# A change to a kernel

A Trainium2 kernel in Tile. Each change is traced through the code before it is run; then its result is given, and at the end why.

## The inputs

From the reference program:

~~~python
D_MODEL = 2048
BATCH = 1
SEQ = 256
DEPTH = 1
GLA_HEADS = 4
GLA_KEY_DIM = D_MODEL // 2
GLA_VALUE_DIM = D_MODEL
GLA_HEAD_K = GLA_KEY_DIM // GLA_HEADS
GLA_HEAD_V = GLA_VALUE_DIM // GLA_HEADS
GK_RANK = 16
GATE_LOGIT_NORMALIZER = 16.0
CHUNK = 64
CONV_WIDTH = D_MODEL
CONV_K = 3
FFN_HIDDEN = ((8 * D_MODEL + 3 * 256 - 1) // (3 * 256)) * 256
EPS = 1e-6
IN_SPLITS = [
    GLA_KEY_DIM,
    GLA_KEY_DIM,
    GLA_VALUE_DIM,
    GLA_VALUE_DIM,
    GK_RANK,
    CONV_WIDTH,
    CONV_WIDTH,
    CONV_WIDTH,
    D_MODEL,
    D_MODEL,
]
IN_COLS = int(sum(IN_SPLITS))
SPLIT_IDX = [int(i) for i in np.cumsum(IN_SPLITS)[:-1]]
kernel_name = "hybrid_gla_shortconv_gated_merge"
_drawn_inputs = setup_inputs
def setup_inputs(seed: int = 0) -> dict:
    key = jax.random.key(seed)
    ks = jax.random.split(key, 12)
    f32 = jnp.float32
    nrm = lambda k, shape, scale: jax.random.normal(k, shape, f32) * scale
    return {
        "x": nrm(ks[0], (BATCH, SEQ, D_MODEL), 1.0),
        "mix_norm_w": 1.0 + nrm(ks[1], (DEPTH, D_MODEL), 0.02),
        "w_in": nrm(ks[2], (DEPTH, D_MODEL, IN_COLS), D_MODEL ** -0.5),
        "w_gk_up": nrm(ks[3], (DEPTH, GK_RANK, GLA_KEY_DIM), GK_RANK ** -0.5),
        "b_gk_up": nrm(ks[4], (DEPTH, GLA_KEY_DIM), 0.1),
        "gla_norm_w": 1.0 + nrm(ks[5], (DEPTH, GLA_HEAD_V), 0.02),
        "conv_w": nrm(ks[6], (DEPTH, CONV_K, CONV_WIDTH), CONV_K ** -0.5),
        "w_out": nrm(ks[7], (DEPTH, D_MODEL, D_MODEL), D_MODEL ** -0.5),
        "ffn_norm_w": 1.0 + nrm(ks[8], (DEPTH, D_MODEL), 0.02),
        "w_gate_up": nrm(ks[9], (DEPTH, D_MODEL, 2 * FFN_HIDDEN), D_MODEL ** -0.5),
        "w_down": nrm(ks[10], (DEPTH, FFN_HIDDEN, D_MODEL), FFN_HIDDEN ** -0.5),
        "final_norm_w": 1.0 + nrm(ks[11], (D_MODEL,), 0.02),
    }
def setup_inputs(seed=0):
    import zlib
    import numpy as np
    out = dict(_drawn_inputs(seed))
    spreads = {}
    factors = {'b_gk_up': 4.433, 'gla_norm_w': 8.0, 'ffn_norm_w': 4.424, 'final_norm_w': 2.909}
    for name, (base, spread) in spreads.items():
        noise = np.random.default_rng([zlib.crc32(name.encode()), seed]).standard_normal(out[name].shape)
        drawn = base * np.exp(spread * noise) if base else spread * noise
        out[name] = __import__('jax').numpy.asarray(drawn.astype(out[name].dtype))
    for name, factor in factors.items():
        out[name] = (out[name] * factor).astype(out[name].dtype)
    return out
~~~

## The kernel

This version passes the check below. Parts that the changes do not touch are left out, as marked.

~~~python
from contextlib import ExitStack
import concourse.bass as bass
import concourse.tile as tile
from concourse import mybir
from concourse._compat import with_exitstack
from concourse.masks import make_identity
F32 = mybir.dt.float32
F32R = mybir.dt.float32r
I8 = mybir.dt.int8
AF = mybir.ActivationFunctionType
ALU = mybir.AluOpType
AX = mybir.AxisListType
P = 128
T = 256
NT = T // P
D = 2048
KC = D // P
H = 4
DK = 256
DV = 512
C = 64
NCH = T // C
# ... lines 23 to 26 left out
PIECE = 1024
# ... lines 28 to 31 left out
GK0 = 6144
GB0 = 6160
GC0 = 8208
XC0 = 10256
MA0 = 12304
MB0 = 14352
def plan():
    groups = []
    def w_in(key, c0, n):
        groups.append((key, "w_in", 0, KC, c0, n))
    for i in range(H):
        w_in(f"k{i}", K0 + i * 256, 256)
        w_in(f"q{i}", Q0 + i * 256, 256)
        w_in(f"v{i}", V0 + i * 512, 512)
    for i in range(4):
        for name, c0 in (("gc", GC0), ("xc", XC0), ("gb", GB0), ("g", G0), ("ma", MA0), ("mb", MB0)):
# ... lines 48 to 65 stand in the diff
        n = PIECE // w
# ... lines 67 to 112 stand in the diff
        count["tick"] += 1
        due = [p for p in pending if p[0] <= count["tick"]]
# ... lines 115 to 120 stand in the diff
        return ready.pop((key, k0))
    def used(n=1):
        count["used"] += n
        for _ in range(n):
            tick()
    def mm3(ps, sh, sl, mh, ml, first, last):
# ... lines 127 to 144 stand in the diff
        hi, lo, n = piece
        for k in range(n):
            kk = k0 + k
            for m in range(2):
# ... lines 149 to 155 stand in the diff
                if each and key == keys[0]:
                    each(k0)
                used()
# ... lines 159 to 176 stand in the diff
    xh = aT.tile([P, KC, T], F32R, tag="ah", name="xh")
    xl = aT.tile([P, KC, T], F32R, tag="al", name="xl")
    def start(xs, a, b):
        nc.sync.dma_start(xs[:, 0:b - a, :], xt[:, a * T:b * T].rearrange("p (k t) -> p k t", t=T))
        if a == 0:
            nc.sync.dma_start(cols, cols_in)
        for j in range(b - a):
            k = a + j
            nc.scalar.activation(xh[:, k, :], xs[:, j, :], AF.Copy, scale=mixc[:, k:k + 1])
            nc.vector.scalar_tensor_tensor(out=xl[:, k, :], in0=xs[:, j, :], scalar=mixc[:, k:k + 1],
                                           in1=xh[:, k, :].bitcast(F32), op0=ALU.mult, op1=ALU.subtract)
    def split_gkw():
        nc.sync.dma_start(gkr, gkw_in.rearrange("p (k r) -> p k r", r=RANK))
        nc.scalar.copy(gw[:, :, 0:RANK], gkr)
        nc.vector.tensor_tensor(out=gw[:, :, RANK:2 * RANK], in0=gkr, in1=gw[:, :, 0:RANK].bitcast(F32),
                                op=ALU.subtract)
    h = res.tile([P, NT, D], F32, name="h")
    xv = x.rearrange("(t p) d -> p t d", p=P)
    xs0 = wraw.tile([P, 4, T], F32, tag="raw", name="xs")
    hooks[(0, 0)] = lambda: start(xs0, 0, 2)
    hooks[(0, 2)] = lambda: start(xs0[:, 2:4, :], 2, 4)
    hooks[(1, 0)] = split_gkw
    for q in range(1, 4):
        hooks[(2 * q, 0)] = lambda q=q: start(wraw.tile([P, 4, T], F32, tag="raw", name="xs"), 4 * q, 4 * q + 4)
    def square_sum(src, acc):
        junk = junk_pool.tile([P, 512], F32, tag="junk", name="junk")
        nc.scalar.activation(junk[:, :src.shape[-1]], src, AF.Square, accum_out=acc)
# ... lines 204 to 229 stand in the diff
            nc.tensor.matmul(gk_ps, lhsT=gw[:, k, :], rhs=xh[:, k, :], start=False, stop=k == KC - 1)
    ident = const.tile([P, P], F32, name="ident")
# ... lines 232 to 243 stand in the diff
    gks = gpool.tile([96, T], F32R, tag="gks", name="gks")
    def load_h(j):
        nc.sync.dma_start(h[:, :, j * 512:(j + 1) * 512], xv[:, :, j * 512:(j + 1) * 512])
    def load_rest():
        nc.sync.dma_start(gku, gku_in)
        nc.sync.dma_start(gnb, gnw.to_broadcast([P, DV]))
    def make_constants():
# ... lines 251 to 257 stand in the diff
            nc.vector.tensor_copy(mask[:, t, :], maskf)
        nc.gpsimd.memset(restart, 1.0)
        nc.gpsimd.memset(restart.rearrange("p (n c) -> p n c", c=C)[:, :, 0:1], 0.0)
    def x_squares(j):
        for t in range(NT):
            square_sum(h[:, t, j * 512:(j + 1) * 512], ssx4[:, t, j:j + 1])
    def x_rstd():
# ... lines 265 to 271 stand in the diff
            nc.tensor.matmul(rb_ps[:, t * P:(t + 1) * P], lhsT=spread, rhs=ident, start=True, stop=True)
        nc.vector.tensor_copy(rb, rb_ps)
    def split_up():
        nc.scalar.copy(gus, gku)
        nc.vector.tensor_tensor(out=gus[64:96, :], in0=gku[64:96, :], in1=gus[64:96, :].bitcast(F32),
                                op=ALU.subtract)
    later(3, make_constants)
    for j in range(4):
        later(H_AT[j], lambda j=j: load_h(j))
        later(SQ_AT[j], lambda j=j: x_squares(j))
    later(6, load_rest)
    later(9, split_up)
    later(11, x_rstd)
    later(12, spread_rstd)
    first = mm_cols(["k0", "q0"], xh, xl, gk_chunks)
    def split_low():
        nc.vector.tensor_tensor(out=gkl, in0=gk_ps[0:32, :], in1=rb[0:32, :], op=ALU.mult)
        nc.scalar.copy(gks[0:32, :], gkl)
        nc.vector.tensor_tensor(out=gks[32:64, :], in0=gkl, in1=gks[0:32, :].bitcast(F32), op=ALU.subtract)
        nc.scalar.copy(gks[64:96, :], gkl)
# ... lines 292 to 298 stand in the diff
            m = m0 + j
            nc.scalar.activation(za[:, m, :], zp[:, j, :], AF.Abs, bias=bgk[:, m:m + 1])
            nc.vector.tensor_scalar(out=zm[:, m, :], in0=zp[:, j, :], scalar1=bgk[:, m:m + 1], scalar2=0.0,
                                    op0=ALU.add, op1=ALU.min)
    bc = gpool.tile([P, NM, T], F32, tag="bc", name="bc")
    eq = gpool.tile([P, NM, T], F32, tag="eq", name="eq")
    ek = gpool.tile([P, NM, T], F32, tag="ek", name="ek")
    exk = gpool.tile([P, NM, P], F32, tag="exk", name="exk")
    exq = gpool.tile([P, NM, P], F32, tag="exq", name="exq")
    inv = 1.0 / 16.0
    def ch(n):
        return bc[:, :, n * C:(n + 1) * C]
    def last(n):
        return bc[:, :, (n + 1) * C - 1:(n + 1) * C].to_broadcast([P, NM, C])
    def log_decay():
        nc.scalar.activation(za, za, AF.Ln)
        nc.vector.tensor_tensor(out=zm, in0=zm, in1=za, op=ALU.add)
    def sum_decay(m0):
        for m in range(m0, m0 + 4):
            nc.vector.tensor_tensor_scan(out=bc[:, m, :], data0=restart, data1=zm[:, m, :],
                                         initial=0.0, op0=ALU.mult, op1=ALU.add)
    def tables_within():
        for n in (0, 2):
            nc.vector.tensor_tensor(out=eq[:, :, n * C:(n + 1) * C], in0=ch(n), in1=last(n), op=ALU.subtract)
            nc.vector.tensor_copy(eq[:, :, (n + 1) * C:(n + 2) * C], ch(n + 1))
        nc.scalar.activation(ek, eq, AF.Exp, scale=-inv)
    def tables_across():
        nc.gpsimd.tensor_tensor(out=exk[:, :, 0:C], in0=last(0), in1=ch(0), op=ALU.subtract)
        nc.gpsimd.tensor_tensor(out=exk[:, :, 0:C], in0=exk[:, :, 0:C], in1=last(1), op=ALU.add)
        nc.gpsimd.tensor_tensor(out=exk[:, :, C:P], in0=last(1), in1=ch(1), op=ALU.subtract)
        nc.gpsimd.tensor_copy(exq[:, :, 0:C], ch(2))
        nc.gpsimd.tensor_tensor(out=exq[:, :, C:P], in0=ch(3), in1=last(2), op=ALU.add)
        nc.scalar.activation(exk, exk, AF.Exp, scale=inv)
        nc.scalar.activation(exq, exq, AF.Exp, scale=inv)
    def at(tick, fn):
        later(tick - count["tick"], fn)
    at(13, split_low)
    for i in range(4):
        at(14 + i // 2, lambda i=i: decay_logits(2 * i))
    at(17, lambda: nc.scalar.activation(za, za, AF.Sigmoid))
    at(19, log_decay)
    at(20, lambda: sum_decay(0))
    at(21, lambda: sum_decay(4))
    at(22, tables_within)
    at(23, lambda: nc.scalar.activation(eq, eq, AF.Exp, scale=inv))
    at(25, tables_across)
    def decayed(i, kr, qr):
        ms = slice(2 * i, 2 * i + 2)
        for e, r in ((eq, qr), (ek, kr), (exq, qr[:, :, P:T]), (exk, kr[:, :, 0:P])):
# ... lines 348 to 354 stand in the diff
            for j, m in enumerate(ms):
                nc.tensor.matmul(ps[:, t, :], lhsT=ek[:, m, ts], rhs=eq[:, m, ts], start=j == 0, stop=j == 1)
        for j, m in enumerate(ms):
            nc.tensor.matmul(ps[:, 2, :], lhsT=exk[:, m, :], rhs=exq[:, m, :], start=j == 0, stop=j == 1)
        raw = gpool.tile([P, 3, P], F32, tag="scr", name="scr")
        nc.gpsimd.memset(raw[:, 0:2, :], 0.0)
        nc.vector.copy_predicated(out=raw[:, 0:2, :], mask=mask, data=ps[:, 0:2, :])
        nc.scalar.copy(raw[:, 2, :], ps[:, 2, :])
        sh = gpool.tile([P, 3, P], F32R, tag="sch", name="sch", bufs=2)
        nc.scalar.copy(sh, raw)
# ... lines 365 to 376 stand in the diff
        for t in range(NT):
            nc.scalar.copy(o[:, t, hs], ps[t])
            square_sum(o[:, t, hs], sso[:, t, i:i + 1])
    for i in range(H):
        kps, qps = first if i == 0 else mm_cols([f"k{i}"], xh, xl) + mm_cols([f"q{i}"], xh, xl)
        kr = gpool.tile([P, 2, T], F32, tag="kr", name="kr", bufs=2)
        qr = gpool.tile([P, 2, T], F32, tag="qr", name="qr", bufs=2)
        def scale_rows(kps=kps, qps=qps, kr=kr, qr=qr):
            for j in range(2):
                nc.vector.tensor_tensor(out=kr[:, j, :], in0=kps[j], in1=rb, op=ALU.mult)
                nc.vector.scalar_tensor_tensor(out=qr[:, j, :], in0=qps[j], scalar=DK ** -0.5, in1=rb,
                                               op0=ALU.mult, op1=ALU.mult)
        if i == 0:
            at(13, scale_rows)
        else:
            scale_rows()
        now = count["tick"]
        at(max(now + 1, 27 + i), lambda i=i, kr=kr, qr=qr: decayed(i, kr, qr))
        at(max(now + 3, 29 + i), lambda i=i: scores(i))
        vps = mm_tok(f"v{i}", KC, 512, xh, xl)
        vh = gpool.tile([P, NT, DV], F32R, tag="vh", name="vh")
        vl = gpool.tile([P, NT, DV], F32R, tag="vl", name="vl")
        for t in range(NT):
            nc.scalar.activation(vh[:, t, :], vps[t], AF.Copy, scale=r1[:, t:t + 1])
            nc.vector.scalar_tensor_tensor(out=vl[:, t, :], in0=vps[t], scalar=r1[:, t:t + 1],
                                           in1=vh[:, t, :].bitcast(F32), op0=ALU.mult, op1=ALU.subtract)
        at(max(count["tick"] + 1, 31), lambda i=i, vh=vh, vl=vl: attend(i, vh, vl))
    ro = const.tile([P, NT, H], F32, name="ro")
    later(3, lambda: rstd_of(sso, DV, ro))
    mh = ml = ew = None
    def conv(i, u, cv):
        cs = slice(i * 512, (i + 1) * 512)
        taps = ew.tile([P, 3, 512], F32, tag="taps", name="taps")
        nc.scalar.dma_start(taps, conv_w[:, :, cs].to_broadcast([P, 3, 512]))
        u1 = ew.tile([P, NT, 512], F32, tag="u1", name="u1")
        u2 = ew.tile([P, NT, 512], F32, tag="u2", name="u2")
        nc.gpsimd.memset(u1[0:1, 0, :], 0.0)
        nc.gpsimd.memset(u2[0:2, 0, :], 0.0)
        nc.scalar.dma_start(u1[1:113, :, :], u[0:112, :, :])
        nc.scalar.dma_start(u1[113:128, :, :], u[112:127, :, :])
        nc.scalar.dma_start(u1[0:1, 1, :], u[127:128, 0, :])
        nc.scalar.dma_start(u2[2:114, :, :], u[0:112, :, :])
        nc.scalar.dma_start(u2[114:128, :, :], u[112:126, :, :])
        nc.scalar.dma_start(u2[0:2, 1, :], u[126:128, 0, :])
        def taps_of(j):
            return taps[:, j:j + 1, :].to_broadcast([P, NT, 512])
        nc.vector.tensor_tensor(out=u2, in0=u2, in1=taps_of(0), op=ALU.mult)
        nc.vector.tensor_tensor(out=u1, in0=u1, in1=taps_of(1), op=ALU.mult)
        nc.vector.tensor_tensor(out=u1, in0=u1, in1=u2, op=ALU.add)
        nc.vector.tensor_tensor(out=cv, in0=u, in1=taps_of(2), op=ALU.mult)
        nc.vector.tensor_tensor(out=cv, in0=cv, in1=u1, op=ALU.add)
    for i in range(4):
        cs = slice(i * 512, (i + 1) * 512)
# ... lines 430 to 438 stand in the diff
        xc = mm_tok(f"xc{i}", KC, 512, xh, xl)
        for t in range(NT):
            nc.vector.scalar_tensor_tensor(out=u[:, t, :], in0=xc[t], scalar=r1[:, t:t + 1], in1=u[:, t, :],
                                           op0=ALU.mult, op1=ALU.mult)
        yb = ew.tile([P, NT, 512], F32, tag="yb", name="yb")
        later(1, lambda i=i, u=u, yb=yb: conv(i, u, yb))
        gb = mm_tok(f"gb{i}", KC, 512, xh, xl)
        for t in range(NT):
            nc.vector.scalar_tensor_tensor(out=yb[:, t, :], in0=gb[t], scalar=r1[:, t:t + 1], in1=yb[:, t, :],
                                           op0=ALU.mult, op1=ALU.mult)
        g = mm_tok(f"g{i}", KC, 512, xh, xl)
        ya = ew.tile([P, NT, 512], F32, tag="ya", name="ya")
        on = ew.tile([P, NT, 512], F32, tag="u2", name="on")
        for t in range(NT):
            nc.scalar.activation(ya[:, t, :], g[t], AF.Sigmoid, scale=r1[:, t:t + 1])
            nc.vector.scalar_tensor_tensor(out=ya[:, t, :], in0=g[t], scalar=r1[:, t:t + 1], in1=ya[:, t, :],
                                           op0=ALU.mult, op1=ALU.mult)
            nc.vector.scalar_tensor_tensor(out=on[:, t, :], in0=o[:, t, cs], scalar=ro[:, t, i:i + 1], in1=gnb,
                                           op0=ALU.mult, op1=ALU.mult)
        nc.vector.tensor_tensor(out=ya, in0=ya, in1=on, op=ALU.mult)
        ma = mm_tok(f"ma{i}", KC, 512, xh, xl)
        for t in range(NT):
            nc.scalar.activation(on[:, t, :], ma[t], AF.Sigmoid, scale=r1[:, t:t + 1])
        nc.vector.tensor_tensor(out=ya, in0=ya, in1=on, op=ALU.mult)
        mb = mm_tok(f"mb{i}", KC, 512, xh, xl)
        sb = ew.tile([P, NT, 512], F32, tag="u1", name="sb")
        for t in range(NT):
            nc.scalar.activation(sb[:, t, :], mb[t], AF.Sigmoid, scale=r1[:, t:t + 1])
            nc.vector.tensor_tensor(out=sb[:, t, :], in0=sb[:, t, :], in1=yb[:, t, :], op=ALU.mult)
            nc.vector.tensor_tensor(out=sb[:, t, :], in0=sb[:, t, :], in1=ya[:, t, :], op=ALU.add)
            later(2, lambda i=i, t=t, sb=sb: transpose_block(sb[:, t, :], t, mh, ml, 4 * i))
# ... lines 470 to 502 stand in the diff
        nc.scalar.dma_start(ov[:, t, 512:1024], h[:, t, 512:1024])
        nc.vector.scalar_tensor_tensor(out=h[:, t, c0:], in0=h[:, t, c0:], scalar=r3, in1=finb[:, c0:],
# ... lines 505 to 556 stand in the diff
_OUTS = [((256, 2048), "float32")]
def _layout(inputs):
    import numpy as np
    f = {k: np.asarray(v)[0] for k, v in inputs.items() if k != "final_norm_w"}
    x = np.ascontiguousarray(f["x"])
    arrays = {
        "x": x,
        "xt": x.T.reshape(KC, P, T).transpose(1, 0, 2).reshape(P, KC * T),
        "cols": np.concatenate(
            [f["mix_norm_w"].reshape(KC, P).T, f["b_gk_up"].reshape(NM, P).T, f["ffn_norm_w"].reshape(KC, P).T], axis=1
        ),
        "gkw": f["w_in"][:, GK0:GK0 + RANK].reshape(KC, P, RANK).transpose(1, 0, 2).reshape(P, KC * RANK),
        "gku": np.concatenate([f["w_gk_up"]] * 6, axis=0),
        "gnw": f["gla_norm_w"].reshape(1, DV),
        "conv_w": f["conv_w"].reshape(1, 3, D),
        "finw": np.asarray(inputs["final_norm_w"]).reshape(1, D),
    }
    sources = {"w_in": f["w_in"], "w_out": f["w_out"], "w_gu": f["w_gate_up"], "w_dn": f["w_down"]}
    pieces = piece_list()
    for mat, w in sources.items():
        mine = [p for p in pieces if p[1] == mat]
        packed = np.empty((len(mine), P, PIECE), w.dtype)
        for j, (_, _, r0, _, n, c0, width) in enumerate(mine):
            block = w[r0:r0 + n * P, c0:c0 + width].reshape(n, P, width).transpose(1, 0, 2)
            packed[j] = block.reshape(P, PIECE)
        arrays[mat] = packed
    return {k: np.ascontiguousarray(a) for k, a in arrays.items()}
def kernel(**inputs):
# ... lines 585 to 591 left out
    for name, a in _layout(inputs).items():
        arrays[f"in_{name}_dram"] = a
        args.append(nc.dram_tensor(f"in_{name}_dram", a.shape, _mybir.dt.from_np(a.dtype), kind="ExternalInput").ap())
    for i, (shape, dtype) in enumerate(_OUTS):
        dt = _mybir.dt.from_np(_np.dtype(dtype))
        args.append(nc.dram_tensor(f"out_{i}_dram", shape, dt, kind="ExternalOutput").ap())
# ... lines 598 to 601 left out
~~~

## The check

Each version is built for the chip and then run in the instruction-level simulator with its race detector on. The run must end, and the outputs must be finite and agree with the reference within bounds. A version can fail by a data race, a semaphore race, a deadlock, NaN or inf, wrong values, a read of memory that it has not written, or a refusal by the build. The simulator fills memory that was never written with NaN and refuses most reads of bytes that still belong to an earlier tile. Tile gives a tile its slot at its first write; tiles of one tag take their slots in the order in which the code first writes them, while other ready work may be reordered; a deadlock over slots is found when the kernel is built.

## Change 1, to the kernel above

~~~diff
--- before.py
+++ after.py
@@ -48,18 +48,17 @@
             w_in(f"{name}{i}", c0 + i * 512, 512)
     for n in range(4):
         groups.append((f"wo{n}", "w_out", 0, KC, n * 512, 512))
-    for half, (f0, f1) in enumerate(HALVES):
+    for p, (f0, f1) in enumerate(PARTS):
         for f in range(f0, f1):
             groups.append((f"fg{f}", "w_gu", 0, KC, f * 512, 512))
             groups.append((f"fu{f}", "w_gu", 0, KC, FF + f * 512, 512))
-        for n, (c0, w) in enumerate(DOWN[half]):
-            groups.append((f"dn{half}_{n}", "w_dn", f0 * 512, (f1 - f0) * 4, c0, w))
+        for n, (c0, w) in enumerate(DOWN[p]):
+            groups.append((f"dn{p}_{n}", "w_dn", f0 * 512, (f1 - f0) * 4, c0, w))
     return groups
-HALVES = ((0, 6), (6, 11))
-DOWN = (
-    ((0, 512), (512, 512), (1024, 512), (1536, 512)),
-    ((0, 512), (512, 512), (1024, 512), (1536, 256), (1792, 256)),
-)
+PARTS = ((0, 4), (4, 8), (8, 11))
+WHOLE = ((0, 512), (512, 512), (1024, 512), (1536, 512))
+DOWN = (WHOLE, WHOLE, ((0, 512), (512, 512), (1024, 512), (1536, 256), (1792, 256)))
+SEVEN = (0, 2, 4, 6, 8, 10)
 def piece_list():
     out = []
     for key, mat, r0, nk, c0, w in plan():
@@ -67,46 +66,124 @@
         out.append([(key, mat, r0 + k * P, k, min(n, nk - k), c0, w) for k in range(0, nk, n)])
     first = [p for pair in zip(out[0], out[1]) for p in pair]
     return first + [p for g in out[2:] for p in g]
+def seven_list(f):
+    sums = [(f"s{f}", (what, q)) for q in range(4) for what in ("11", "t1", "t3", "t2", "t4")]
+    return sums + [(f"s{f}", (what, q)) for q in range(4) for what in ("21", "22")]
+def eight_list(f):
+    return [(f"{m}{f}", k) for m in ("fg", "fu") for k in range(0, KC, 2)]
+def merged(part):
+    f0, f1 = PARTS[part]
+    sevens = [e for f in range(f0, f1) if f in SEVEN for e in seven_list(f)]
+    eights = [e for f in range(f0, f1) if f not in SEVEN for e in eight_list(f)]
+    total, at = 0, []
+    for e in sevens:
+        total += 2 if e[1][0][0] == "t" else 1
+        at.append(total)
+    places = [(a / total, 0, n, e) for n, (a, e) in enumerate(zip(at, sevens))] if sevens else []
+    places += [((n + 0.9) / len(eights), 1, n, e) for n, e in enumerate(eights)]
+    return [e for _, _, _, e in sorted(places)]
+def down_list(part):
+    f0, f1 = PARTS[part]
+    ends = {}
+    for i, (key, _) in enumerate(merged(part)):
+        ends[int(key.lstrip("sfgu"))] = i
+    fs = sorted(ends, key=ends.get)
+    def of(n, f):
+        step = PIECE // DOWN[part][n][1]
+        return [(f"dn{part}_{n}", k) for k in range(4 * (f - f0), 4 * (f - f0) + 4, step)]
+    out = [e for f in fs for n in (0, 1) for e in of(n, f)]
+    return out + [e for n in range(2, len(DOWN[part])) for f in fs for e in of(n, f)]
+def stream_list():
+    pieces = [(p[0], p[3]) for p in piece_list()]
+    out = [e for e in pieces if e[0][:2] not in ("fg", "fu", "dn")]
+    for part in range(len(PARTS)):
+        out += merged(part)
+        out += down_list(part)
+    return out
 @with_exitstack
 def block_kernel(ctx, tc, x, xt, cols_in, gkw_in, gku_in, gnw, conv_w, finw, w_in, w_out, w_gu, w_dn, out):
     nc = tc.nc
     mats = {"w_in": w_in, "w_out": w_out, "w_gu": w_gu, "w_dn": w_dn}
     const = ctx.enter_context(tc.tile_pool(name="const", bufs=1))
     res = ctx.enter_context(tc.tile_pool(name="res", bufs=1))
-    wraw = ctx.enter_context(tc.tile_pool(name="wraw", bufs=6))
-    whi = ctx.enter_context(tc.tile_pool(name="whi", bufs=6))
-    wlo = ctx.enter_context(tc.tile_pool(name="wlo", bufs=6))
+    wraw = ctx.enter_context(tc.tile_pool(name="wraw", bufs=5))
+    whi = ctx.enter_context(tc.tile_pool(name="whi", bufs=5))
+    wlo = ctx.enter_context(tc.tile_pool(name="wlo", bufs=5))
     junk_pool = ctx.enter_context(tc.tile_pool(name="junk", bufs=1))
     small = ctx.enter_context(tc.tile_pool(name="small", bufs=2))
     aT = ctx.enter_context(tc.tile_pool(name="aT", bufs=1))
-    pmm = ctx.enter_context(tc.tile_pool(name="pmm", bufs=6, space=bass.MemoryType.PSUM))
-    pax = ctx.enter_context(tc.tile_pool(name="pax", bufs=2, space=bass.MemoryType.PSUM))
-    LOOK = 5
-    stream = piece_list()
-    at_matrix = {}
+    psum = ctx.enter_context(tc.tile_pool(name="psum", bufs=1, space=bass.MemoryType.PSUM))
+    turn = {"b": 0, "ax": 0}
+    def bank(shape, name, tag=None):
+        if tag is None:
+            tag = f"b{turn['b'] % 6}"
+            turn["b"] += 1
+        return psum.tile(shape, F32, tag=tag, name=name)
+    def aux(shape, name):
+        turn["ax"] += 1
+        return bank(shape, name, f"ax{turn['ax'] % 2}")
+    LOOK = 4
+    stream = stream_list()
+    index, rows = {}, {}
+    for key, mat, _, k0, n, _, w in piece_list():
+        index[(key, k0)] = (mat, rows.get(mat, 0), n, w)
+        rows[mat] = rows.get(mat, 0) + 1
     ready = {}
     hooks = {}
     count = {"loaded": 0, "used": 0, "tick": 0}
     pending = []
+    held = {}
+    def fetch(key, k0, pool=wraw, tag="raw"):
+        mat, j, n, w = index[(key, k0)]
+        raw = pool.tile([P, n, w], F32, tag=tag, name=tag)
+        nc.sync.dma_start(raw, mats[mat][j].rearrange("p (k c) -> p k c", c=w))
+        return raw
+    def split_tiles(n, w):
+        return (whi.tile([P, n, w], F32R, tag="hi", name="hi"), wlo.tile([P, n, w], F32R, tag="lo", name="lo"), n)
+    def split(raw, piece, a=0, b=None):
+        hi, lo, n = piece
+        ks = slice(a, b or n)
+        nc.scalar.copy(hi[:, ks, :], raw[:, ks, :])
+        nc.vector.tensor_tensor(out=lo[:, ks, :], in0=raw[:, ks, :], in1=hi[:, ks, :].bitcast(F32), op=ALU.subtract)
+    def sum_of(key, what, q):
+        fg, fu = key.replace("s", "fg"), key.replace("s", "fu")
+        if what == "21":
+            return fetch(fg, 4 * q + 2)
+        if what == "22":
+            return fetch(fu, 4 * q + 2)
+        if what == "11":
+            held["y"] = fetch(fg, 4 * q, dpool, "y")
+            return held["y"]
+        y = held["y"]
+        if what == "t1":
+            held["x"] = fetch(fu, 4 * q, dpool, "x")
+            raw = wraw.tile([P, 2, 512], F32, tag="raw", name="raw")
+            nc.vector.tensor_tensor(out=raw, in0=y, in1=held["x"], op=ALU.add)
+            return raw
+        other = y if what == "t2" else fetch(fu if what == "t3" else fg, 4 * q + 2)
+        x = held["x"]
+        nc.vector.tensor_tensor(out=x, in0=x, in1=other, op=ALU.add)
+        return x
     def load_piece():
         i = count["loaded"]
         count["loaded"] += 1
-        key, mat, _, k0, n, _, w = stream[i]
-        j = at_matrix.get(mat, 0)
-        at_matrix[mat] = j + 1
-        raw = wraw.tile([P, n, w], F32, tag="raw", name="raw")
-        hi = whi.tile([P, n, w], F32R, tag="hi", name="hi")
-        lo = wlo.tile([P, n, w], F32R, tag="lo", name="lo")
-        step = n // 2 if i == 0 else n
-        for a in range(0, n, step):
-            b = a + step
-            if (i, a) in hooks:
-                hooks.pop((i, a))()
-            nc.sync.dma_start(raw[:, a:b, :], mats[mat][j, :, a * w:b * w].rearrange("p (k c) -> p k c", c=w))
-            nc.scalar.copy(hi[:, a:b, :], raw[:, a:b, :])
-            nc.vector.tensor_tensor(out=lo[:, a:b, :], in0=raw[:, a:b, :], in1=hi[:, a:b, :].bitcast(F32),
-                                    op=ALU.subtract)
-        ready[(key, k0)] = (hi, lo, n)
+        key, k0 = stream[i]
+        if isinstance(k0, tuple):
+            raw = sum_of(key, *k0)
+            piece = split_tiles(2, 512)
+            split(raw, piece)
+        else:
+            mat, j, n, w = index[(key, k0)]
+            raw = wraw.tile([P, n, w], F32, tag="raw", name="raw")
+            piece = split_tiles(n, w)
+            step = n // 2 if i == 0 else n
+            for a in range(0, n, step):
+                b = a + step
+                if (i, a) in hooks:
+                    hooks.pop((i, a))()
+                nc.sync.dma_start(raw[:, a:b, :], mats[mat][j, :, a * w:b * w].rearrange("p (k c) -> p k c", c=w))
+                split(raw, piece, a, b)
+        ready[(key, k0)] = piece
     def later(delay, fn):
         pending.append((count["tick"] + delay, fn))
     def tick():
@@ -115,6 +192,14 @@
         for p in due:
             pending.remove(p)
             p[1]()
+        if spaced and spaced[0][0] <= count["tick"] and count["tick"] >= count["free"]:
+            spaced.pop(0)[1]()
+            count["free"] = count["tick"] + count["gap"]
+    spaced = []
+    count["free"] = 0
+    count["gap"] = 2
+    def one_at_a_time(delay, fn):
+        spaced.append((count["tick"] + delay, fn))
     def take(key, k0):
         while count["loaded"] < len(stream) and count["loaded"] <= count["used"] + LOOK:
             load_piece()
@@ -127,18 +212,18 @@
         nc.tensor.matmul(ps, lhsT=sh, rhs=ml, start=first, stop=False)
         nc.tensor.matmul(ps, lhsT=sl, rhs=mh, start=False, stop=False)
         nc.tensor.matmul(ps, lhsT=sh, rhs=mh, start=False, stop=last)
-    def tok_piece(ps, t, piece, k0, nk, ah, al):
+    def tok_piece(ps, t, piece, k0, first, last, ah, al):
         hi, lo, n = piece
         ts = slice(t * P, (t + 1) * P)
         for k in range(n):
             kk = k0 + k
-            mm3(ps, ah[:, kk, ts], al[:, kk, ts], hi[:, k, :], lo[:, k, :], kk == 0, kk == nk - 1)
+            mm3(ps, ah[:, kk, ts], al[:, kk, ts], hi[:, k, :], lo[:, k, :], first and k == 0, last and k == n - 1)
     def mm_tok(key, nk, w, ah, al):
-        ps = [pmm.tile([P, w], F32, tag="mm", name=f"{key}_{t}") for t in range(NT)]
+        ps = [bank([P, w], f"{key}_{t}") for t in range(NT)]
         for k0 in range(0, nk, PIECE // w):
             piece = take(key, k0)
             for t in range(NT):
-                tok_piece(ps[t], t, piece, k0, nk, ah, al)
+                tok_piece(ps[t], t, piece, k0, k0 == 0, k0 + piece[2] == nk, ah, al)
             used()
         return ps
     def col_piece(ps, piece, k0, ah, al):
@@ -149,7 +234,7 @@
                 ms = slice(m * P, (m + 1) * P)
                 mm3(ps[m], hi[:, k, ms], lo[:, k, ms], ah[:, kk, :], al[:, kk, :], kk == 0, kk == KC - 1)
     def mm_cols(keys, ah, al, each=None):
-        ps = {key: [pmm.tile([P, T], F32, tag="mm", name=f"{key}_{m}") for m in range(2)] for key in keys}
+        ps = {key: [bank([P, T], f"{key}_{m}") for m in range(2)] for key in keys}
         for k0 in range(0, KC, 4):
             for key in keys:
                 col_piece(ps[key], take(key, k0), k0, ah, al)
@@ -159,18 +244,18 @@
         return [ps[key] for key in keys]
     cols = const.tile([P, 40], F32, name="cols")
     mixc, bgk, ffc = cols[:, 0:16], cols[:, 16:24], cols[:, 24:40]
-    warm = const.tile([P, 512], mybir.dt.bfloat16, name="warm")
+    mix = ExitStack()
+    mpool = ctx.enter_context(tc.tile_pool(name="mpool", bufs=1))
+    gla = ExitStack()
+    gpool = gla.enter_context(tc.tile_pool(name="gpool", bufs=1))
+    warm = gpool.tile([P, 512], mybir.dt.bfloat16, name="warm")
     nc.vector.memset(warm, 0.0)
     spare = const.tile([P, 2], F32, name="spare")
     nc.vector.memset(spare, 0.0)
     nc.scalar.copy(spare[:, 1:2], spare[:, 0:1])
-    warm_ps = pax.tile([P, 512], F32, tag="ax", name="warm_ps")
+    warm_ps = aux([P, 512], "warm_ps")
     for i in range(WARM):
         nc.tensor.matmul(warm_ps, lhsT=warm[:, :P], rhs=warm, start=True, stop=True)
-    mix = ExitStack()
-    mpool = mix.enter_context(tc.tile_pool(name="mpool", bufs=1))
-    gla = ExitStack()
-    gpool = gla.enter_context(tc.tile_pool(name="gpool", bufs=1))
     gw = gpool.tile([P, KC, P], F32R, tag="bc", name="gw")
     nc.gpsimd.memset(gw.bitcast(F32)[:, :, 32:P], 0.0)
     gkr = gpool.tile([P, KC, RANK], F32, tag="gkr", name="gkr")
@@ -204,26 +289,37 @@
     def rstd_of(ss, n, r):
         nc.scalar.activation(r, ss, AF.Sqrt, bias=eps, scale=1.0 / n)
         nc.vector.reciprocal(r, r)
-    def transpose_gain(c0, hi, lo):
-        ps = pax.tile([P, 2, T], F32, tag="ax", name="tr")
-        for j in range(2):
-            for t in range(NT):
-                nc.tensor.transpose(out=ps[:, j, t * P:(t + 1) * P],
-                                    in_=h[:, t, (c0 + j) * P:(c0 + j + 1) * P], identity=ident)
-        for j in range(2):
-            c = c0 + j
-            nc.scalar.activation(hi[:, c, :], ps[:, j, :], AF.Copy, scale=ffc[:, c:c + 1])
-            nc.vector.scalar_tensor_tensor(out=lo[:, c, :], in0=ps[:, j, :], scalar=ffc[:, c:c + 1],
-                                           in1=hi[:, c, :].bitcast(F32), op0=ALU.mult, op1=ALU.subtract)
-    def transpose_block(src, t, hi, lo, c0):
-        ps = pax.tile([P, 4, P], F32, tag="ax", name="trb")
+    def transpose_gain(q, hi, lo, shi, slo):
+        raw = dpool.tile([P, 4, T], F32, tag="sg7", name="hraw")
+        for m in range(2):
+            ps = aux([P, 2, T], "tr")
+            for j in range(2):
+                for t in range(NT):
+                    c = 4 * q + 2 * m + j
+                    nc.tensor.transpose(out=ps[:, j, t * P:(t + 1) * P], in_=h[:, t, c * P:(c + 1) * P], identity=ident)
+            for j in range(2):
+                c = 4 * q + 2 * m + j
+                nc.scalar.activation(raw[:, 2 * m + j, :], ps[:, j, :], AF.Copy, scale=ffc[:, c:c + 1])
+        cs = slice(4 * q, 4 * q + 4)
+        nc.scalar.copy(hi[:, cs, :], raw)
+        nc.vector.tensor_tensor(out=lo[:, cs, :], in0=raw, in1=hi[:, cs, :].bitcast(F32), op=ALU.subtract)
+        sums = dpool.tile([P, 4, 2, P], F32, tag="sg8", name="hsum")
+        a11, a21 = raw[:, 0:2, 0:P], raw[:, 0:2, P:T]
+        a12, a22 = raw[:, 2:4, 0:P], raw[:, 2:4, P:T]
+        for s, p, m in ((0, a21, a22), (1, a11, sums[:, 0]), (2, a21, a11), (3, a12, sums[:, 1])):
+            nc.vector.tensor_tensor(out=sums[:, s], in0=p, in1=m, op=ALU.subtract)
+        nc.scalar.copy(shi[:, q], sums)
+        nc.vector.tensor_tensor(out=slo[:, q], in0=sums, in1=shi[:, q].bitcast(F32), op=ALU.subtract)
+    def transpose_block(src, t, hi, lo, c0, ps=None):
+        if ps is None:
+            ps = aux([P, 4, P], "trb")
         for j in range(4):
             nc.tensor.transpose(out=ps[:, j, :], in_=src[:, j * P:(j + 1) * P], identity=ident)
         ts = slice(t * P, (t + 1) * P)
         nc.scalar.copy(hi[:, c0:c0 + 4, ts], ps)
         nc.vector.tensor_tensor(out=lo[:, c0:c0 + 4, ts], in0=ps,
                                 in1=hi[:, c0:c0 + 4, ts].bitcast(F32), op=ALU.subtract)
-    gk_ps = pax.tile([P, T], F32, tag="ax", name="gk_ps")
+    gk_ps = aux([P, T], "gk_ps")
     def gk_chunks(k0):
         for k in range(k0, k0 + 4):
             nc.tensor.matmul(gk_ps, lhsT=gw[:, k, :], rhs=xl[:, k, :], start=k == 0, stop=False)
@@ -232,12 +328,12 @@
     ones = const.tile([P, P], F32, name="ones")
     eps = const.tile([P, 1], F32, name="eps")
     gnb = const.tile([P, DV], F32, name="gnb")
-    mask = const.tile([P, NT, P], I8, name="mask")
-    restart = const.tile([P, T], F32, name="restart")
+    mask = gpool.tile([P, NT, P], I8, name="mask")
+    restart = gpool.tile([P, T], F32, name="restart")
     ssx4 = const.tile([P, NT, 4], F32, name="ssx4")
     ssx = const.tile([P, NT], F32, name="ssx")
     r1 = const.tile([P, NT], F32, name="r1")
-    rb = const.tile([P, T], F32, name="rb")
+    rb = gpool.tile([P, T], F32, name="rb")
     gku = gpool.tile([P, NT * DV], F32, tag="vl", name="gku")[0:96, :]
     gus = gpool.tile([P, NT * DV], F32R, tag="vh", name="gus")[0:96, :]
     gkl = gpool.tile([32, T], F32, tag="gkl", name="gkl")
@@ -251,7 +347,7 @@
         make_identity(nc, ident)
         nc.gpsimd.memset(ones, 1.0)
         nc.gpsimd.memset(eps, EPS)
-        maskf = const.tile([P, P], F32, name="maskf")
+        maskf = gpool.tile([P, P], F32, name="maskf")
         nc.gpsimd.affine_select(out=maskf, in_=ones, pattern=[[1, P]], compare_op=ALU.is_ge,
                                 fill=0.0, base=0, channel_multiplier=-1)
         for t in range(NT):
@@ -265,7 +361,7 @@
         nc.vector.tensor_reduce(out=ssx, in_=ssx4, axis=AX.X, op=ALU.add)
         rstd_of(ssx, D, r1)
     def spread_rstd():
-        rb_ps = pax.tile([P, T], F32, tag="ax", name="rb_ps")
+        rb_ps = aux([P, T], "rb_ps")
         for t in range(NT):
             spread = small.tile([P, P], F32, tag="spread", name="spread")
             nc.vector.tensor_scalar(out=spread, in0=ones, scalar1=r1[:, t:t + 1], scalar2=None, op0=ALU.mult)
@@ -292,7 +388,7 @@
     za = gpool.tile([P, NM, T], F32, tag="ek", name="za")
     zm = gpool.tile([P, NM, T], F32, tag="eq", name="zm")
     def decay_logits(m0):
-        zp = pax.tile([P, 2, T], F32, tag="ax", name="zp")
+        zp = aux([P, 2, T], "zp")
         for j in range(2):
             nc.tensor.matmul(zp[:, j, :], lhsT=gus[:, (m0 + j) * P:(m0 + j + 1) * P], rhs=gks, start=True, stop=True)
         for j in range(2):
@@ -348,7 +444,7 @@
             nc.vector.tensor_tensor(out=e[:, ms], in0=e[:, ms], in1=r, op=ALU.mult)
     sc = {}
     def scores(i):
-        ps = pax.tile([P, 3, P], F32, tag="ax", name="sc_ps")
+        ps = aux([P, 3, P], "sc_ps")
         ms = (2 * i, 2 * i + 1)
         for t in range(NT):
             ts = slice(t * P, (t + 1) * P)
@@ -365,12 +461,12 @@
         sl = gpool.tile([P, 3, P], F32R, tag="scl", name="scl", bufs=2)
         nc.vector.tensor_tensor(out=sl, in0=raw, in1=sh.bitcast(F32), op=ALU.subtract)
         sc[i] = (sh, sl)
-    o = mpool.tile([P, NT, D], F32, name="o")
+    o = mpool.tile([P, NT, D], F32, tag="o", name="o")
     sso = const.tile([P, NT, H], F32, name="sso")
     def attend(i, vh, vl):
         hs = slice(i * DV, (i + 1) * DV)
         sh, sl = sc.pop(i)
-        ps = [pax.tile([P, DV], F32, tag="ax", name="o_ps") for t in range(NT)]
+        ps = [aux([P, DV], "o_ps") for t in range(NT)]
         mm3(ps[0], sh[:, 0, :], sl[:, 0, :], vh[:, 0, :], vl[:, 0, :], True, True)
         mm3(ps[1], sh[:, 2, :], sl[:, 2, :], vh[:, 0, :], vl[:, 0, :], True, False)
         mm3(ps[1], sh[:, 1, :], sl[:, 1, :], vh[:, 1, :], vl[:, 1, :], False, True)
@@ -430,9 +526,10 @@
         gc = mm_tok(f"gc{i}", KC, 512, xh, xl)
         if ew is None:
             gla.close()
+            mpair = ctx.enter_context(tc.tile_pool(name="mpair", bufs=1))
             ew = mix.enter_context(tc.tile_pool(name="ew", bufs=1))
-            mh = ew.tile([P, KC, T], F32R, name="mh")
-            ml = ew.tile([P, KC, T], F32R, name="ml")
+            mh = mpair.tile([P, KC, T], F32R, tag="mh", name="mh")
+            ml = mpair.tile([P, KC, T], F32R, tag="ml", name="ml")
         u = ew.tile([P, NT, 512], F32, tag="u", name="u")
         for t in range(NT):
             nc.scalar.activation(u[:, t, :], gc[t], AF.Copy, scale=r1[:, t:t + 1])
@@ -470,33 +567,35 @@
     hh = aT.tile([P, KC, T], F32R, tag="ah", name="hh")
     hl = aT.tile([P, KC, T], F32R, tag="al", name="hl")
     ssh = const.tile([P, NT, 4], F32, name="ssh")
+    mix.close()
+    dpool = ctx.enter_context(tc.tile_pool(name="dpool", bufs=1))
+    sh = mpool.tile([P, 4, 4, 2, P], F32R, tag="o", name="sh")
+    sl = dpool.tile([P, 4, 4, 2, P], F32R, name="sl")
     for n in range(4):
         cs = slice(n * 512, (n + 1) * 512)
         po = mm_tok(f"wo{n}", KC, 512, mh, ml)
         for t in range(NT):
             nc.vector.tensor_tensor(out=h[:, t, cs], in0=po[t], in1=h[:, t, cs], op=ALU.add)
             square_sum(h[:, t, cs], ssh[:, t, n:n + 1])
-        later(1, lambda n=n: transpose_gain(4 * n, hh, hl))
-        later(1, lambda n=n: transpose_gain(4 * n + 2, hh, hl))
+        later(1, lambda n=n: transpose_gain(n, hh, hl, sh, sl))
     r2 = const.tile([P, NT], F32, name="r2")
     def ffn_rstd():
         s = const.tile([P, NT], F32, name="ssh2")
         nc.vector.tensor_reduce(out=s, in_=ssh, axis=AX.X, op=ALU.add)
         rstd_of(s, D, r2)
     later(1, ffn_rstd)
-    fpool = finb = None
-    nd = len(DOWN[1])
+    nd = len(DOWN[-1])
     ssf = const.tile([P, NT, nd], F32, name="ssf")
     ov = out.rearrange("(t p) d -> p t d", p=P)
     def finish(t):
-        c0 = DOWN[1][-1][0]
+        c0 = DOWN[-1][-1][0]
         part = const.tile([P, 1], F32, name=f"part{t}")
         nc.vector.tensor_reduce(out=part, in_=ssf[:, t, 0:nd - 1], axis=AX.X, op=ALU.add)
         nc.vector.tensor_scalar(out=part, in0=part, scalar1=1.0 / D, scalar2=EPS, op0=ALU.mult, op1=ALU.add)
         r3 = const.tile([P, 1], F32, name=f"r3_{t}")
         nc.scalar.activation(r3, ssf[:, t, nd - 1:nd], AF.Sqrt, bias=part, scale=1.0 / D)
         nc.vector.reciprocal(r3, r3)
-        c0, w = DOWN[1][-1]
+        c0, w = DOWN[-1][-1]
         nc.vector.tensor_scalar(out=h[:, t, 0:512], in0=h[:, t, 0:512], scalar1=r3, scalar2=None, op0=ALU.mult)
         nc.sync.dma_start(ov[:, t, 0:512], h[:, t, 0:512])
         nc.scalar.activation(h[:, t, 512:1024], h[:, t, 512:1024], AF.Copy, scale=r3)
@@ -505,52 +604,137 @@
                                        op0=ALU.mult, op1=ALU.mult)
         nc.vector.tensor_scalar(out=h[:, t, 1024:c0], in0=h[:, t, 1024:c0], scalar1=r3, scalar2=None, op0=ALU.mult)
         nc.sync.dma_start(ov[:, t, 1024:], h[:, t, 1024:])
-    for half, (f0, f1) in enumerate(HALVES):
-        nk = (f1 - f0) * 4
-        acth = actl = None
-        for f in range(f0, f1):
-            pg = mm_tok(f"fg{f}", KC, 512, hh, hl)
-            if fpool is None:
-                mix.close()
-                fpool = ctx.enter_context(tc.tile_pool(name="fpool", bufs=1))
-                finb = fpool.tile([P, D], F32, name="finb")
-                nc.scalar.dma_start(finb, finw.to_broadcast([P, D]))
-            if acth is None:
-                acth = fpool.tile([P, 24, T], F32R, tag="acth", name="acth")
-                actl = fpool.tile([P, 24, T], F32R, tag="actl", name="actl")
-            sg = fpool.tile([P, NT, 512], F32, tag="sg", name="sg", bufs=2)
+    def quad(ps, pair, piece, first, last):
+        hi, lo, n = piece
+        for j in range(n):
+            ah, al = pair(j)
+            mm3(ps, ah, al, hi[:, j, :], lo[:, j, :], first and j == 0, last and j == n - 1)
+    def block_of(t, c0):
+        ts = slice(t * P, (t + 1) * P)
+        return lambda j: (hh[:, c0 + j, ts], hl[:, c0 + j, ts])
+    def sum_block(s, q):
+        return lambda j: (sh[:, q, s, j, :], sl[:, q, s, j, :])
+    def silu_gain(dst, src, t):
+        nc.scalar.activation(dst, src, AF.Sigmoid, scale=r2[:, t:t + 1])
+        times(dst, src, t)
+    def times(dst, src, t):
+        nc.vector.scalar_tensor_tensor(out=dst, in0=src, scalar=r2[:, t:t + 1], in1=dst, op0=ALU.mult, op1=ALU.mult)
+    def eights(f, put):
+        sg = dpool.tile([P, NT, 512], F32, tag="sg8", name="sg8")
+        for m in ("fg", "fu"):
+            ps = [bank([P, 512], f"{m}{f}_{t}", tag) for t, tag in enumerate(("b5", "ax1"))]
+            for k0 in range(0, KC, 2):
+                piece = yield
+                for t in range(NT):
+                    tok_piece(ps[t], t, piece, k0, k0 == 0, k0 == KC - 2, hh, hl)
             for t in range(NT):
-                nc.scalar.activation(sg[:, t, :], pg[t], AF.Sigmoid, scale=r2[:, t:t + 1])
-                nc.vector.scalar_tensor_tensor(out=sg[:, t, :], in0=pg[t], scalar=r2[:, t:t + 1],
-                                               in1=sg[:, t, :], op0=ALU.mult, op1=ALU.mult)
-            pu = mm_tok(f"fu{f}", KC, 512, hh, hl)
+                if m == "fg":
+                    silu_gain(sg[:, t, :], ps[t], t)
+                else:
+                    times(sg[:, t, :], ps[t], t)
+                    put(2, sg[:, t, :], t)
+    sevens_done = [0]
+    def sevens(f, put):
+        turn7 = 2 * sevens_done[0]
+        sevens_done[0] += 1
+        pa, pb, pc, pd, pe = (bank([P, 512], f"p{f}_{i}", f"b{(turn7 + i) % 5}") for i in range(5))
+        sg = dpool.tile([P, NT, 512], F32, tag="sg7", name="sg7")
+        v2, v3, g1, u1 = (dpool.tile([P, 512], F32, tag=n, name=n) for n in ("v2", "v3", "g1", "u1"))
+        for q in range(4):
+            for ps, pair in ((pa, block_of(0, 4 * q)), (pb, sum_block(0, q)), (pd, sum_block(2, q)),
+                             (pc, sum_block(1, q)), (pe, block_of(1, 4 * q + 2))):
+                piece = yield
+                quad(ps, pair, piece, q == 0, q == 3)
+                if q < 3:
+                    continue
+                if ps is pa:
+                    nc.scalar.copy(v2, pa)
+                elif ps is pc:
+                    nc.vector.tensor_tensor(out=v2, in0=pc, in1=v2, op=ALU.subtract)
+                    nc.vector.tensor_tensor(out=v3, in0=pd, in1=v2, op=ALU.add)
+                    nc.vector.tensor_tensor(out=u1, in0=pb, in1=v3, op=ALU.add)
+                elif ps is pe:
+                    nc.vector.tensor_tensor(out=g1, in0=pe, in1=v3, op=ALU.subtract)
+                    silu_gain(sg[:, 1, :], g1, 1)
+                    times(sg[:, 1, :], u1, 1)
+                    put(4, sg[:, 1, :], 1)
+        for q in range(4):
+            for ps, pair in ((pa, block_of(0, 4 * q + 2)), (pb, sum_block(3, q))):
+                piece = yield
+                hi, lo, n = piece
+                for j in range(n):
+                    ah, al = pair(j)
+                    nc.tensor.matmul(ps, lhsT=ah, rhs=lo[:, j, :], start=False, stop=False, skip_group_check=True)
+                    nc.tensor.matmul(ps, lhsT=al, rhs=hi[:, j, :], start=False, stop=False, skip_group_check=True)
+                    nc.tensor.matmul(ps, lhsT=ah, rhs=hi[:, j, :], start=False, stop=q == 3 and j == n - 1,
+                                     skip_group_check=True)
+                if q == 3 and ps is pa:
+                    silu_gain(sg[:, 0, :], pa, 0)
+        nc.vector.tensor_tensor(out=u1, in0=pb, in1=v2, op=ALU.add)
+        times(sg[:, 0, :], u1, 0)
+        put(3, sg[:, 0, :], 0)
+    def hidden(part, acth, actl):
+        f0, f1 = PARTS[part]
+        order = [f for f in range(f0, f1)]
+        going = {}
+        def begin(f):
+            def put(delay, src, t):
+                one_at_a_time(delay, lambda: transpose_act(src, t, acth, actl, 4 * (f - f0)))
+            g = (sevens if f in SEVEN else eights)(f, put)
+            next(g)
+            return g
+        for key, k0 in merged(part):
+            f = int(key.lstrip("sfgu"))
+            if f not in going:
+                going[f] = begin(f)
+            try:
+                going[f].send(take(key, k0))
+            except StopIteration:
+                pass
+            used()
+    def transpose_act(src, t, hi, lo, c0):
+        transpose_block(src, t, hi, lo, c0, bank([P, 4, P], "trb", "ax0"))
+    finb = None
+    for half, (f0, f1) in enumerate(PARTS):
+        acth = mpair.tile([P, 16, T], F32R, tag="mh", name="acth")
+        actl = mpair.tile([P, 16, T], F32R, tag="ml", name="actl")
+        count["gap"] = 2
+        hidden(half, acth, actl)
+        count["gap"] = 1
+        if half == len(PARTS) - 1:
+            finb = mpool.tile([P, D], F32, tag="o", name="finb")
+            nc.scalar.dma_start(finb, finw.to_broadcast([P, D]))
+        down = down_list(half)
+        of = {n: [e for e in down if e[0] == f"dn{half}_{n}"] for n in range(len(DOWN[half]))}
+        pd, kept = {}, {}
+        for e in down:
+            key, k0 = e
+            n = int(key.split("_")[1])
+            c0, w = DOWN[half][n]
+            cs = slice(c0, c0 + w)
+            last = half == len(PARTS) - 1 and n == nd - 1
+            if e == of[n][0]:
+                pd[n] = [bank([P, w], f"{key}_{t}") for t in range(NT)]
+            piece = take(key, k0)
+            if last:
+                kept[e] = piece
+                if e != of[n][-1]:
+                    continue
             for t in range(NT):
-                nc.vector.scalar_tensor_tensor(out=sg[:, t, :], in0=pu[t], scalar=r2[:, t:t + 1],
-                                               in1=sg[:, t, :], op0=ALU.mult, op1=ALU.mult)
-                later(1, lambda f=f, t=t, sg=sg, a=acth, b=actl, f0=f0:
-                      transpose_block(sg[:, t, :], t, a, b, 4 * (f - f0)))
-        for n, (c0, w) in enumerate(DOWN[half]):
-            cs = slice(c0, c0 + w)
-            key = f"dn{half}_{n}"
-            last = half == 1 and n == nd - 1
-            if not last:
-                pd = mm_tok(key, nk, w, acth, actl)
-            else:
-                pd = [pmm.tile([P, w], F32, tag="mm", name=f"{key}_{t}") for t in range(NT)]
-                ks = range(0, nk, PIECE // w)
-                held = [take(key, k0) for k0 in ks]
-            for t in range(NT):
-                if last:
-                    for k0, piece in zip(ks, held):
-                        tok_piece(pd[t], t, piece, k0, nk, acth, actl)
-                nc.vector.tensor_tensor(out=h[:, t, cs], in0=pd[t], in1=h[:, t, cs], op=ALU.add)
-                if half == 1:
+                for g in (of[n] if last else [e]):
+                    tok_piece(pd[n][t], t, kept[g] if last else piece, g[1], g == of[n][0], g == of[n][-1], acth, actl)
+                if e != of[n][-1]:
+                    continue
+                nc.vector.tensor_tensor(out=h[:, t, cs], in0=pd[n][t], in1=h[:, t, cs], op=ALU.add)
+                if half == len(PARTS) - 1:
                     square_sum(h[:, t, cs], ssf[:, t, n:n + 1])
                     if not last:
                         nc.vector.tensor_tensor(out=h[:, t, cs], in0=h[:, t, cs], in1=finb[:, cs], op=ALU.mult)
                     else:
                         finish(t)
-    assert not pending and not ready and count["loaded"] == len(stream)
+            if not last:
+                used()
+    assert not pending and not spaced and not ready and count["loaded"] == len(stream)
 H_AT = (2, 4, 6, 8)
 SQ_AT = (5, 7, 9, 11)
 WARM = 9
~~~

### Trace

**Step 1. The hunks in order.**
- `plan`: two halves become `PARTS = ((0,4),(4,8),(8,11))`, with `DOWN` per part.
- New list functions build the load order of the feed-forward pieces.
- Pools: `wraw`, `whi`, `wlo` 6 to 5, `LOOK` 5 to 4. PSUM becomes one pool with tags `b0..b5`, `ax0`, `ax1`.
- - `load_piece`: `sum_of` builds weight sums in a `wraw` tile (t1) and in `dpool` tag `x`; tag `y` holds the fetched `fg` piece.
- `tick`: a second queue, `spaced`.
- `tok_piece` takes explicit first/last flags.
- `mpool` moves to `ctx`; `warm`, `mask`, `restart`, `rb`, `maskf` move to `gpool`.
- `transpose_gain` also fills `sh`, `sl`.
- `mh`, `ml` move to `mpair`; `mix.close()` moves before the `wo` loop.
- The feed-forward becomes generators `sevens` and `eights`; down pieces are interleaved.

**Step 2. Are the pieces found in the right DRAM rows?** `index` numbers rows in `piece_list()` order per matrix, and `_layout` packs in that order. `fg` steps by 2, so `fetch(fg, 4*q+2)` exists. `dn` keys run 0, 2, ..., or 0, 4, ... at width 256; `of` yields the same. Each key is loaded once as a plain piece or through sums.

**Step 3. Five slots.** `take` loads while `loaded <= used + 4`. With used = 0, pieces 0..4 load; piece 5 loads after piece 0's matmuls are emitted. The last down group has w = 256 and 12 chunks, three kept pieces; five slots hold them. For `gk_chunks(12)` at piece 6, hook `(6, 0)` has run by then.

**Step 4. Can `x` or `y` block?** Per q: "11" fetches y; t1 fetches x and adds into a `wraw` tile; t3 adds to x; t2 adds y; t4 adds again. The next y is written after t2's read, the next x after t4's split. No release depends on a matmul emitted later. `dpool` exists before `s0` is prefetched, which happens in `wo3`.

**Step 5. The algebra.** Let B11, B21 be the two K halves of fg, and B12, B22 of fu. The sums are S0 = A21−A22, S1 = A11−S0, S2 = A21−A11, S3 = A12−S1. The weights are T1 = B11+B12, T3 = B12+B22, T2 = B11+B12+B22, T4 = T2+B21. Then v2 = S1·T2 − A11·B11 and v3 = v2 + S2·T3 = −A21·B11 + A22·T2. u1 = S0·T1 + v3 = A21·B12 + A22·B22, right for fu, token block 1. g1 = A22·T4 − v3 = A21·B11 + A22·B21, right. `pa` gains A12·B21. `pb` + S3·B22 + v2 reduces to A11·B12 + A12·B22, right. The consumer loop order pa, pb, pd, pc, pe matches "11", t1, t3, t2, t4.

**Step 6. Resuming `pa` and `pb`.** The second pass uses `start=False` throughout. The Trainium skill's PSUM page says bits stay set after the last flag and that a synchronised read leaves them alone. Each tag is a separate bank, so no other `start=True` clears them. The reads `nc.scalar.copy(v2, pa)` and `in0=pb, in1=v3` are emitted before the resumed writes, and Tile orders the pair. Each VectorE instruction has one PSUM tensor input.

**Step 7. PSUM tags.** `warm_ps` takes ax1, `gk_ps` ax0. `rb_ps` at tick 12 takes ax1 while `gk_ps` lives; the first `zp` takes ax0 at tick 14, after `split_low` at 13. The first `sevens` uses b0..b4; the second, with `turn7 = 2`, has pa b2, pb b3, pc b4, pd b0, pe b1, all with earlier readers already emitted. `eights` uses b5 and ax1, activation transposes ax0. `transpose_gain(3)` runs at the first `used()` of `hidden`, before fg1 first writes ax1.

**Step 8. Are `acth` chunks written before the down matmuls?** Part 0: sevens total 88; the last eights place is 31.9/32 = 0.997, the last seven 1.0. With τ the tick before the final entry is counted, fu3 puts two entries due τ+1 and s2 puts one due τ+3. They issue at τ+1, τ+3, τ+4. Down order is f = 1, 0, 3, 2 with four entries each for n = 0, 1; f = 3 starts at τ+9. Part 1 has the same form. Part 2: order 8, 9, 10; f = 9 starts at τ+5 and f = 10 at τ+9. All are in time.

**Step 9. Reused scratch.** sg8's next tile is first written eight `eights` entries after the previous puts; sg7's next at the twentieth entry of the next seven. `hraw` and `hsum` for q = 3 are written before either. `sh` follows `o` after its reads; `finb` follows `sh` after f = 10.

**Step 10. Space in the last phase, in bytes.** res 16384, weights 61440, junk 2048, small 1024, aT 32768, mpool 16384, mpair 32768. dpool: 16384 + 4·4096 + 4·2048 = 40960. Sum 203776. Visible const tiles: gnb 2048, ident and ones 1024, cols 160, and about fifteen small ones at 32 to 64 each, near 3800. About 207600 against about 212,800: it fits by roughly 5 KiB.

**Step 11. `mix.close()` before the `wo` loop.** The last `mb3` queues `later(2, ... transpose_block(sb[:, t, :], ...))` for t = 0, 1, and `sb` lies in `ew`. These two calls are emitted in `wo0`, after the close. Could `dpool` overwrite `sb` first? `hraw` depends on `h` after `wo0`, which needs `mh` chunks 12..15, written from those very transposes. The first `y` DMA is emitted in `wo3`. `sl`, `x` and `v2` come later still. The data chain therefore orders the overwrite by `hraw`; for the `y` and `x` DMAs the order rests on Tile's wait for the users of the released pool. Tile's release depends on all accessors; whether it admits an accessor traced after the close is not printed. This stays the open risk.

**Step 12. Moved GLA tiles.** `rb`, `mask`, `restart` are used only by GLA functions. The last `attend` is due one tick after v3, and `gla.close()` follows the eight ticks of gc0. It closes.

**Step 13. Weighing.** Algebra, slots, banks, the spaced queue and space all close. The riskiest new access is the read of `sb` after `mix.close()`; its bytes are protected from the `hraw` write because `wo0` needs `mh` from that read first, and from the `y` and `x` DMAs only by Tile's wait for the users of the released pool. The forecast is a pass, with doubt on that point.

Verdict before the run: it passes the check (chance of passing: 70 in 100).

### Result

The version passed the check. It also gave the right result on a Trainium2 chip.

## Why change 1 passed

A near version read memory that it had not written, or went out of bounds:

~~~text
RuntimeError: Attempt to read data for sbuf tensor acth_6535 (id: 1021) accessed memory that's potentially conflicting with
  - mh_2249 (line 519, id: 317)
~~~

From that version to this one (the hunks that bear on the fault; 5 others are left out):

~~~diff
--- before.py
+++ after.py
@@ -83,4 +83,15 @@
     places += [((n + 0.9) / len(eights), 1, n, e) for n, e in enumerate(eights)]
     return [e for _, _, _, e in sorted(places)]
+def down_list(part):
+    f0, f1 = PARTS[part]
+    ends = {}
+    for i, (key, _) in enumerate(merged(part)):
+        ends[int(key.lstrip("sfgu"))] = i
+    fs = sorted(ends, key=ends.get)
+    def of(n, f):
+        step = PIECE // DOWN[part][n][1]
+        return [(f"dn{part}_{n}", k) for k in range(4 * (f - f0), 4 * (f - f0) + 4, step)]
+    out = [e for f in fs for n in (0, 1) for e in of(n, f)]
+    return out + [e for n in range(2, len(DOWN[part])) for f in fs for e in of(n, f)]
 def stream_list():
     pieces = [(p[0], p[3]) for p in piece_list()]
@@ -88,5 +99,5 @@
     for part in range(len(PARTS)):
         out += merged(part)
-        out += [e for e in pieces if e[0].startswith(f"dn{part}_")]
+        out += down_list(part)
     return out
 @with_exitstack
@@ -184,7 +195,8 @@
         if spaced and spaced[0][0] <= count["tick"] and count["tick"] >= count["free"]:
             spaced.pop(0)[1]()
-            count["free"] = count["tick"] + 2
+            count["free"] = count["tick"] + count["gap"]
     spaced = []
     count["free"] = 0
+    count["gap"] = 2
     def one_at_a_time(delay, fn):
         spaced.append((count["tick"] + delay, fn))
@@ -621,5 +633,5 @@
                 else:
                     times(sg[:, t, :], ps[t], t)
-                    put(3, sg[:, t, :], t)
+                    put(2, sg[:, t, :], t)
     sevens_done = [0]
     def sevens(f, put):
@@ -661,5 +673,5 @@
         nc.vector.tensor_tensor(out=u1, in0=pb, in1=v2, op=ALU.add)
         times(sg[:, 0, :], u1, 0)
-        put(4, sg[:, 0, :], 0)
+        put(3, sg[:, 0, :], 0)
     def hidden(part, acth, actl):
         f0, f1 = PARTS[part]
@@ -685,26 +697,34 @@
     finb = None
     for half, (f0, f1) in enumerate(PARTS):
-        nk = (f1 - f0) * 4
         acth = mpair.tile([P, 16, T], F32R, tag="mh", name="acth")
         actl = mpair.tile([P, 16, T], F32R, tag="ml", name="actl")
+        count["gap"] = 2
         hidden(half, acth, actl)
+        count["gap"] = 1
         if half == len(PARTS) - 1:
             finb = mpool.tile([P, D], F32, tag="o", name="finb")
             nc.scalar.dma_start(finb, finw.to_broadcast([P, D]))
-        for n, (c0, w) in enumerate(DOWN[half]):
+        down = down_list(half)
+        of = {n: [e for e in down if e[0] == f"dn{half}_{n}"] for n in range(len(DOWN[half]))}
+        pd, kept = {}, {}
+        for e in down:
+            key, k0 = e
+            n = int(key.split("_")[1])
+            c0, w = DOWN[half][n]
             cs = slice(c0, c0 + w)
-            key = f"dn{half}_{n}"
             last = half == len(PARTS) - 1 and n == nd - 1
-            if not last:
-                pd = mm_tok(key, nk, w, acth, actl)
-            else:
-                pd = [bank([P, w], f"{key}_{t}") for t in range(NT)]
-                ks = range(0, nk, PIECE // w)
-                kept = [take(key, k0) for k0 in ks]
+            if e == of[n][0]:
+                pd[n] = [bank([P, w], f"{key}_{t}") for t in range(NT)]
+            piece = take(key, k0)
+            if last:
+                kept[e] = piece
+                if e != of[n][-1]:
+                    continue
             for t in range(NT):
-                if last:
-                    for k0, piece in zip(ks, kept):
-                        tok_piece(pd[t], t, piece, k0, nk, acth, actl)
-                nc.vector.tensor_tensor(out=h[:, t, cs], in0=pd[t], in1=h[:, t, cs], op=ALU.add)
+                for g in (of[n] if last else [e]):
+                    tok_piece(pd[n][t], t, kept[g] if last else piece, g[1], g == of[n][0], g == of[n][-1], acth, actl)
+                if e != of[n][-1]:
+                    continue
+                nc.vector.tensor_tensor(out=h[:, t, cs], in0=pd[n][t], in1=h[:, t, cs], op=ALU.add)
                 if half == len(PARTS) - 1:
                     square_sum(h[:, t, cs], ssf[:, t, n:n + 1])
~~~

The easiest place to break is the read of `acth`/`actl` by the first down matmuls. Python trace order decides it: a chunk must be written by a `spaced` call that `tick` pops before the matmul reading it is emitted.

Count τ as the tick before the last hidden entry's `used()`. In part 0, `fu3` ends one tick earlier, so `put(2, ...)` is due at τ+1 twice and the `put(3, ...)` of s2 at τ+3. They issue at τ+1, τ+3 and, with `count["gap"] = 1`, τ+4. `down_list` takes f in the order 1, 0, 3, 2 over n = 0 and 1, so f = 3 is first read at τ+9 and f = 2 at τ+13.

The near version had delays 3 and 4, a fixed gap of 2, and ascending k. Its writes issue at τ+2, τ+4 and τ+6, yet `dn0_0` with k = 8, the chunks of f = 2, is emitted at τ+5. Token block 0 of those chunks is unwritten then. `acth` reuses tag "mh", so the message names `mh_2249` under `acth`. That fixes part 0; the exact chunk is likely, by this count. The rule on old bytes comes from the check and the message, the order from the code.

The trace in hindsight. The forecast was right. Step 8 decided it: writes at τ+1, τ+3, τ+4 against reads from τ+9 recount correctly, as does part 2 (f = 9 from τ+5). Step 13 ranked another access, `sb` after `mix.close()`, as riskiest.

Step 2 is false in "Each key is loaded once as a plain piece or through sums": for sevens, `fg` at 4q+2 is fetched at "t4" and again at "21", and `fu` at 4q+2 at "t3" and again at "22", so twice. It is harmless, since DRAM rows are only read.

Step 11 is also false in placing `sl` later than the first `y` DMA: `transpose_gain(0, ...)` writes `slo[:, 0]` in `wo1`, while that DMA is emitted in `wo3`. It is harmless, since that write also depends on `h` after `wo0`. Step 11 left Tile's treatment of accessors traced after the close as unprinted; the result shows that this build and run accept it. The pass also supports step 10's space estimate, which guessed the small const tiles.

To carry over. When delayed calls write a reused tile and a loop then reads it, count the tick of each delayed write, spacing included, against the tick of the first read of each chunk, at the end of every part.
